# A change to a kernel

A Trainium2 kernel in Tile. Each change is traced through the code before it is run; then its result is given, and at the end why.

## The inputs

From the reference program:

~~~python
D_MODEL = 2048
BATCH = 1
SEQ = 256
DEPTH = 1
N_META = 16
CONV_CH = D_MODEL
CONV_WIDTH = 31
GLA_HEADS = 4
GLA_DK = D_MODEL // 2 // GLA_HEADS
GLA_DV = D_MODEL // GLA_HEADS
GLA_GATE_RANK = 16
GLA_TAU = 16.0
GLA_CHUNK = 64
PEER_HEADS = 8
PEER_NKEYS = 128
PEER_N = PEER_NKEYS * PEER_NKEYS
PEER_DK = 256
PEER_TOPK = 16
PEER_TOKEN_BLOCK = 128
EPS = 1e-6
COL_CONV = 2 * CONV_CH
COL_Q = GLA_HEADS * GLA_DK
COL_K = GLA_HEADS * GLA_DK
COL_V = GLA_HEADS * GLA_DV
COL_R = GLA_HEADS * GLA_DV
COL_A = GLA_GATE_RANK
COL_MERGE = 2 * D_MODEL
COL_TOTAL = COL_CONV + COL_Q + COL_K + COL_V + COL_R + COL_A + COL_MERGE
N_MEM = 256
N_MIXERS = 2
EXPAND = 2
INNER = EXPAND * D_MODEL
XA_HEADS = 4
XA_WIDTH = INNER // 4
XA_DIM = XA_WIDTH // XA_HEADS
MIX_WIDTH = INNER - XA_WIDTH
DN_HEAD_DIM = 128
DN_V_HEADS = MIX_WIDTH // DN_HEAD_DIM
DN_QK_HEADS = DN_V_HEADS // 2
DN_QK_WIDTH = DN_QK_HEADS * DN_HEAD_DIM
DN_CONV = 4
DN_CHUNK = 64
SB_HEAD_DIM = 128
SB_BLOCK = 128
def setup_inputs(seed=0):
    out = dict(first_inputs(seed))
    for name, value in second_inputs(seed + 1).items():
        if name != "x":
            out[name + "_2"] = value
    return out
def setup_inputs(seed=0):
    import zlib
    import numpy as np
    out = dict(_drawn_inputs(seed))
    spreads = {}
    factors = {'conv_ln_g': 2.966,
     'conv_ln_b': 3.087,
     'gla_norm_g': 3.449,
     'norm_g_2': 3.802,
     'mem_norm_g_2': 8.0,
     'xa_q_norm_g_2': 8.0,
     'xa_k_norm_g_2': 8.0,
     'dn_out_norm_g_2': 6.136}
    for name, (base, spread) in spreads.items():
        noise = np.random.default_rng([zlib.crc32(name.encode()), seed]).standard_normal(out[name].shape)
        drawn = base * np.exp(spread * noise) if base else spread * noise
        out[name] = __import__('jax').numpy.asarray(drawn.astype(out[name].dtype))
    for name, factor in factors.items():
        out[name] = (out[name] * factor).astype(out[name].dtype)
    return out
~~~

## The kernel

This version passes the check below. Parts that the changes do not touch are left out, as marked.

~~~python
import math
from collections import deque
from contextlib import ExitStack
import concourse.bass as bass
import concourse.tile as tile
from concourse import mybir
F32 = mybir.dt.float32
F32R = mybir.dt.float32r
I32 = mybir.dt.int32
U32 = mybir.dt.uint32
BF = mybir.dt.bfloat16
AF = mybir.ActivationFunctionType
OP = mybir.AluOpType
AX = mybir.AxisListType
PSUM = bass.MemoryType.PSUM
D = 2048
KT = D // 128
NT = 256
NM = 16
# ... lines 20 to 26 left out
class Background:
# ... lines 28 to 31 left out
    def add(self, gen, rate):
        self.work.append([gen, rate, 0.0])
        return self.work[-1]
    def tick(self, fine=False):
# ... lines 36 to 38 left out
        for w in list(self.work):
            w[2] += w[1] / 16.0 if fine else w[1]
            while w[2] >= 1.0:
                w[2] -= 1.0
                if next(w[0], StopIteration) is StopIteration:
# ... lines 44 to 46 left out
    def drain(self, item=None):
        self.busy = True
        for w in list(self.work):
            if item is None or w is item:
                for _ in w[0]:
                    pass
                self.work.remove(w)
        self.busy = False
def build(tc, I, out):
    nc = tc.nc
    V, S, T, G = nc.vector, nc.scalar, nc.tensor, nc.gpsimd
    ctx = ExitStack()
    with ctx:
        _build(tc, nc, V, S, T, G, ctx, I, out)
def _build(tc, nc, V, S, T, G, ctx, I, out):
    def pool(name, bufs=1, **kw):
        return tc.tile_pool(name=name, bufs=bufs, reuse_waits="tile", **kw)
    cst = ctx.enter_context(pool("cst"))
    hp = ctx.enter_context(pool("hp"))
    st = ctx.enter_context(pool("stream", bufs=2))
    sm = ctx.enter_context(pool("small", bufs=4))
    pxp = ctx.enter_context(ExitStack())
    xp = pxp.enter_context(pool("xp"))
    ps = ctx.enter_context(pool("ps", bufs=2, space=PSUM))
    def acc():
        return ps.tile([128, 512], F32, name="acc", tag="acc", bufs=4)
    def ptp():
        return ps.tile([128, 512], F32, name="tp", tag="tp", bufs=2)
    def pmm():
        return ps.tile([128, 512], F32, name="mm", tag="mm", bufs=2)
    bg = Background()
    HL = 4
    RW = 4
    HB = 10
# ... lines 81 to 96 stand in the diff
    tok = cst.tile([128, 2], F32, name="tok")
    iota_b = cst.tile([128, 128], BF, name="iota_b")
    ones = cst.tile([128, 128], F32, name="ones")
    lev0 = cst.tile([128, 128], F32, name="lev0")
    plv = ctx.enter_context(ExitStack())
    lev = plv.enter_context(pool("lev", side="right")).tile([128, 7, 128], F32, name="lev")
    prm = cst.tile([128, 128], F32, name="prm")
    half = cst.tile([128, 1], F32, name="half")
    xag = cst.tile([128, 5], F32, name="xag")
    with pool("setup") as su:
        jp = su.tile([128, 128], I32, name="jp")
        G.iota(jp, pattern=[[1, 128]], base=0, channel_multiplier=-1)
        col = su.tile([128, 128], I32, name="col")
        G.iota(col, pattern=[[1, 128]], base=0, channel_multiplier=0)
        row = su.tile([128, 128], I32, name="row")
        G.iota(row, pattern=[[0, 128]], base=0, channel_multiplier=1)
        V.tensor_scalar(ident, jp, 0.0, None, op0=OP.is_equal)
        V.tensor_scalar(triu, jp, 0.0, None, op0=OP.is_ge)
        upper = su.tile([128, 128], F32, name="upper")
        V.tensor_scalar(upper, jp, 0.0, None, op0=OP.is_gt)
        V.tensor_scalar(mneg, triu, 1.0, BIG, op0=OP.subtract, op1=OP.mult)
# ... lines 118 to 122 left out
        V.tensor_tensor(row, row, col, op=OP.bitwise_xor)
# ... lines 124 to 129 left out
        for n, a in enumerate((I["norm1_g"][0], I["conv_b"][0], I["conv_ln_g"][0], I["conv_ln_b"][0],
                               I["gla_norm_g"][0], I["norm_g_2"][0], I["mem_norm_g_2"], I["normf_g"])):
            nc.sync.dma_start(prows[n * 16:(n + 1) * 16, :], a.rearrange("(f p) -> f p", p=128))
        rows = su.tile([5, 128], F32, name="xrows")
        nc.gpsimd.dma_start(rows[0:2], I["xa_q_norm_g_2"].rearrange("o (f p) -> (o f) p", p=128))
        nc.gpsimd.dma_start(rows[2:4], I["xa_k_norm_g_2"].rearrange("o (f p) -> (o f) p", p=128))
        nc.gpsimd.dma_start(rows[4:5], I["dn_out_norm_g_2"])
        p = ptp()
        T.transpose(p[:, :128], prows, ident)
        V.tensor_copy(prm, p[:, :128])
        p = ptp()
        T.transpose(p[:, :5], rows, ident[:5, :5])
        V.tensor_copy(xag, p[:, :5])
        V.tensor_scalar(xag[:, 0:2], xag[:, 0:2], 1.0 / 16.0, None, op0=OP.mult)
    N1, CB, LG, LB, GN, NG, MG, FG = range(8)
    def pcol(v, f):
        return prm[:, v * 16 + f:v * 16 + f + 1]
    def split_store(hi, lo, src, scale=None):
        if scale is None:
            S.copy(hi, src)
            V.tensor_sub(lo, src, hi)
        else:
            S.activation(hi, src, AF.Copy, scale=scale)
            V.scalar_tensor_tensor(lo, src, scale, hi.bitcast(F32), op0=OP.mult, op1=OP.subtract)
    def load(src, shape):
        raw = st.tile([128] + shape, F32, name="raw", tag="raw", bufs=RW)
        if src is not None:
            nc.sync.dma_start(raw, src)
        return raw
    def split_tiles(shape):
        hi = st.tile([128] + shape, F32R, name="hi", tag="hi", bufs=HL)
        lo = st.tile([128] + shape, F32R, name="lo", tag="lo", bufs=HL)
        return hi, lo
    def stream(src, nk, n, tick=True):
        yield from halved(load(src, [nk, n]), nk, n, tick)
    def halved(raw, nk, n, tick=True):
        if tick:
            bg.tick()
        for f in range(2):
            hi, lo = split_tiles([nk // 2, n])
            split_store(hi, lo, raw[:, f * (nk // 2):(f + 1) * (nk // 2)])
            yield f * (nk // 2), hi, lo
    def mm3(o, lh, ll, rh, rl, start, stop):
        T.matmul(o, lhsT=lh, rhs=rh, start=start, stop=False)
        T.matmul(o, lhsT=lh, rhs=rl, start=False, stop=False)
        T.matmul(o, lhsT=ll, rhs=rh, start=False, stop=stop)
        if o.shape[-1] > 256:
            bg.tick(True)
        bg.tick(True)
    def proj_w(w, c0, xh, xl, nt, t0=0):
        a = [acc() for _ in range(2)]
        for kg in range(2):
            src = w[kg * 1024:(kg + 1) * 1024, c0:c0 + 256].rearrange("(k p) n -> p k n", p=128)
            for k0, hi, lo in stream(src, 8, 256):
                for f in range(2):
                    fs = slice(f * 128, (f + 1) * 128)
                    for kk in range(4):
                        k = kg * 8 + k0 + kk
# ... lines 188 to 198 stand in the diff
                        k = kg * 4 + k0 + kk
                        mm3(a[t], xh[:, k, ts], xl[:, k, ts], hi[:, kk], lo[:, kk], k == 0, k == nk - 1)
        return a
    def rsqrt(v, shape, wk=None):
        r = (wk or sm).tile(shape, F32, name="rs_r")
        u = (wk or sm).tile(shape, F32, name="rs_u")
        V.tensor_scalar(u.bitcast(I32), v.bitcast(I32), 1, None, op0=OP.logical_shift_right)
        V.tensor_scalar(r.bitcast(I32), u.bitcast(I32), -1.0, float(0x5F3759DF), op0=OP.mult, op1=OP.add)
        V.tensor_scalar(v, v, -0.5, None, op0=OP.mult)
        for _ in range(3):
            V.tensor_mul(u, r, r)
            V.tensor_mul(u, u, v)
            V.scalar_tensor_tensor(r, u, 1.5, r, op0=OP.add, op1=OP.mult)
        return r
    def rstd_of(ss, n, shape, wk=None):
        v = (wk or sm).tile(shape, F32, name="rs_v")
        V.tensor_scalar(v, ss, 1.0 / n, EPS, op0=OP.mult, op1=OP.add)
        return rsqrt(v, shape, wk)
    def square_sums(srcs, junk):
        ss = sm.tile([128, len(srcs)], F32, name="ssn")
        if any(n < 128 for _, n, _ in srcs):
            V.memset(ss, 1.0)
        for i, (x, n, _) in enumerate(srcs):
            S.activation(junk[:n], x, AF.Square, accum_out=ss[:n, i:i + 1])
        return ss
    def chunk(x, k):
        return x[:, k * 128:(k + 1) * 128]
    def norm_parts(buf, srcs, rs, gcol, xh, xl):
        bv = buf.rearrange("p (b t c) -> p b t c", b=2, t=2)
        def scale(q):
            for t, x in enumerate(srcs):
                S.activation(bv[:, q % 2, t], x[:, q * 512:(q + 1) * 512], AF.Copy, scale=rs[:, t:t + 1])
        scale(0)
        yield
        for k in range(KT):
            if k % 4 == 0 and k < 12:
                scale(k // 4 + 1)
            p = (ptp, pmm)[k % 2]()
            for t in range(2):
                T.transpose(p[:, t * 128:(t + 1) * 128], chunk(bv[:, k // 4 % 2, t], k % 4), ident)
            split_store(xh[:, k], xl[:, k], p[:, :NT], gcol(k))
            yield
    def along(wk, rs, toks, r=None):
        n = sum(n for _, n, _ in toks)
        if r is None:
            r = wk.tile([128, n], F32, name="rB", bufs=1)
        p = pmm()
        for i, (_, n, o) in enumerate(toks):
            dg = wk.tile([n, n], F32, name=f"dg{i}", bufs=1)
            V.tensor_scalar(dg, ident[:n, :n], rs[:n, i:i + 1], None, op0=OP.mult)
            T.matmul(p[:, o:o + n], lhsT=ones[:n], rhs=dg, start=True, stop=True)
        S.copy(r, p[:, :r.shape[1]])
        return r
    def heads_norm(wk, a, dst, scale):
        S.activation(dst, a, AF.Copy, scale=scale)
        q = wk.tile([128, 512], F32, name="hq", tag="hq")
        S.activation(q, dst, AF.Square)
        ss = sm.tile([128, 2], F32, name="ss2")
        V.tensor_reduce(ss, q.rearrange("p (h d) -> p h d", h=2), axis=AX.X, op=OP.add)
        r = rstd_of(ss, 256, [128, 2])
        for h2 in range(2):
            x = dst[:, h2 * 256:(h2 + 1) * 256]
            S.activation(x, x, AF.Copy, scale=r[:, h2:h2 + 1])
    def heads_T(src, dst, f0, g0):
        for f in range(4):
            p = ptp()
            for t in range(2):
                T.transpose(p[:, t * 128:(t + 1) * 128], src[t][:, f * 128:(f + 1) * 128], ident)
            S.activation(dst[:, f0 + f], p[:, :256], AF.Copy, scale=xag[:, g0 + f % 2:g0 + f % 2 + 1])
            yield
    def x_tiles(n=NT):
# ... lines 270 to 286 stand in the diff
    def zeros(x):
        z = cst.tile([128, 128], F32, name="zero", tag="zero", bufs=1)
        V.tensor_scalar(z.bitcast(I32), x.bitcast(I32), 0, None, op0=OP.bitwise_and)
        q = next(zq)
        nc.gpsimd.dma_start(table[:128 * 128 * NT].rearrange("(q p a b) o -> q p a (b o)", q=16, p=128, b=128)[q],
                            z[:, None, :].to_broadcast([128, 16, 128]))
        if q == 0:
            nc.gpsimd.dma_start(table[128 * 128 * NT:].rearrange("(p b) o -> p (b o)", p=2), z[:2])
    pgl = ctx.enter_context(ExitStack())
    gb = pgl.enter_context(pool("glb"))
    b = gb.tile([128, 8, NT], F32, name="b")
    bm = gb.tile([128, 8, NM], F32, name="bm")
    blast = gb.tile([128, 8, 2], F32, name="blast")
    eblast = gb.tile([128, 8], F32, name="eblast")
    it = 1.0 / 16.0
    pga = ctx.enter_context(ExitStack())
# ... lines 303 to 306 left out
    nc.sync.dma_start(wab[:16], I["w_alpha2"][0])
    nc.sync.dma_start(wab[16:17], I["b_alpha"])
    def log_decays():
        wah = ga.tile([128, KT, 16], F32R, name="wah")
        wal = ga.tile([128, KT, 16], F32R, name="wal")
        split_store(wah, wal, wa)
        p = pmm()
        for k in range(KT):
            mm3(p[:16, :NM + NT], wah[:, k], wal[:, k], xh[:, k], xl[:, k], k == 0, k == KT - 1)
        alow = ga.tile([17, NM + NT], F32, name="alow")
        V.memset(alow, 1.0)
        S.copy(alow[:16], p[:16, :NM + NT])
        yield
        la = [ga.tile([n, 1024], F32, name=f"la{n}_{o}") for n, o in ((NM, 0), (128, NM), (128, NM + 128))]
        for l, n, o in zip(la, (NM, 128, 128), (0, NM, NM + 128)):
            for c in range(2):
                cs = slice(c * 512, (c + 1) * 512)
                p = pmm()
# ... lines 325 to 327 left out
                S.activation(e, e, AF.Exp, scale=-1.0)
# ... lines 329 to 331 left out
        for c in range(2):
            for d in range(2):
                p = ptp()
# ... lines 335 to 339 left out
        p = ptp()
        for j in range(8):
            T.matmul(p[:, j * 16:(j + 1) * 16], lhsT=la[0][:, j * 128:(j + 1) * 128], rhs=triu[:NM, :NM],
                     start=True, stop=True)
        S.copy(bm, p[:, :128].rearrange("p (j t) -> p j t", j=8))
        V.tensor_scalar(blast[:, :, 0:1], bm[:, :, NM - 1:NM], it, None, op0=OP.mult)
# ... lines 346 to 349 left out
    pcw = ctx.enter_context(ExitStack())
    cw = pcw.enter_context(pool("cw", side="right")).tile([128, CW * 16], F32, name="cw")
    def conv_pools():
        s = ctx.enter_context(ExitStack())
        w = s.enter_context(pool("hgw", bufs=2, side="right"))
        return s, s.enter_context(pool("hg", side="right")), w
    def glu(hg, hgw, g, f0):
        th = []
        for a in proj_w(w_in, C_CONV + D + g * 256, xh, xl, NM + NT):
            x = hgw.tile([128, NM + NT], F32, name="th", bufs=2)
            S.activation(x, a, AF.Tanh, scale=0.5)
            th.append(x)
        for f, a in enumerate(proj_w(w_in, C_CONV + g * 256, xh, xl, NM + NT)):
            V.scalar_tensor_tensor(hg[:, 2 * g + f - f0, 14:], th[f], 1.0, a, op0=OP.add, op1=OP.mult)
    def taps(hg, f0, n):
        for f in range(f0, f0 + n):
            for j in range(CW):
                w = cw[:, j * 16 + f:j * 16 + f + 1]
                if j == 0:
                    V.tensor_scalar(ca[:, f], hg[:, f - f0, :NT], w, pcol(CB, f), op0=OP.mult, op1=OP.add)
# ... lines 370 to 374 left out
    hg = hgp.tile([128, FA, 14 + NM + NT], F32, name="hg")
    V.memset(hg[:, :, :14], 0.0)
    crows = I["conv_w"][0].rearrange("j (f p) -> (j f) p", p=128)
    p = ptp()
    for n in range(4):
        c = hgw.tile([124, 128], F32, name="crow")
        nc.gpsimd.dma_start(c, crows[n * 124:(n + 1) * 124])
        T.transpose(p[:, n * 124:(n + 1) * 124], c, ident[:124, :124])
    V.tensor_scalar(cw, p[:, :496], 0.5, None, op0=OP.mult)
    pot = phg.enter_context(pool("ot", side="right"))
    ot = pot.tile([128, KT, NT], F32, name="ot")
    bg.add(log_decays(), 1.2)
    for g in range(FA // 2):
        glu(hg, hgw, g, 0)
    bg.drain()
    pga.close()
    gp = pgl.enter_context(pool("gla"))
    gw = pgl.enter_context(pool("glaw", bufs=2))
    bg.add(taps(hg, 0, FA), 4.0)
    def gla_core(hd, kT, qT, vt, vm, rs):
        fd = slice(2 * hd, 2 * hd + 2)
        bb = b[:, fd]
        kk = kT[:, :, NM:]
        att = gp.tile([128, 2, 128], F32, name="att")
        p = pmm()
# ... lines 400 to 403 left out
        V.tensor_mul(att, p[:, :256].rearrange("p (c t) -> p c t", c=2),
                     ident[:, None, :].to_broadcast([128, 2, 128]))
        yield
        for lv in range(7):
# ... lines 408 to 420 left out
            S.activation(E, E, AF.Exp, scale=it)
# ... lines 422 to 424 left out
            p = pmm()
# ... lines 426 to 433 left out
        S.activation(qe, b[:, fd], AF.Exp, scale=it)
        V.tensor_mul(qe, qe, qT)
        kd = gp.tile([128, 2, NM + 128], F32, name="kd")
        for d in range(2):
            S.activation(kd[:, d, :NM], bm[:, 2 * hd + d], AF.Exp, scale=-it, bias=blast[:, 2 * hd + d, 0:1])
            S.activation(kd[:, d, NM:], b[:, 2 * hd + d, :128], AF.Exp, scale=-it, bias=blast[:, 2 * hd + d, 1:2])
        V.tensor_mul(kd, kd, kT[:, :, :NM + 128])
        yield
        kdm = gp.tile([NM, 256], F32, name="kdm")
        kd0 = gp.tile([128, 256], F32, name="kd0")
        for dst, n, o in ((kdm, NM, 0), (kd0, 128, NM)):
            p = ptp()
            for d in range(2):
                T.transpose(p[:n, d * 128:(d + 1) * 128], kd[:, d, o:o + n], ident)
# ... lines 448 to 450 left out
        for d in range(2):
            p = pmm()
# ... lines 453 to 455 left out
        for c in range(2):
            cs = slice(c * 128, (c + 1) * 128)
            po = ptp()
# ... lines 459 to 462 left out
            if c == 0:
                for d in range(2):
                    p = pmm()
                    T.matmul(p, lhsT=kd0[:, d * 128:(d + 1) * 128], rhs=vt[:, 0], start=True, stop=True)
                    V.scalar_tensor_tensor(St[:, d], St[:, d], eblast[:, 2 * hd + d:2 * hd + d + 1], p,
                                           op0=OP.mult, op1=OP.add)
                yield
            ss = sm.tile([128, 1], F32, name="ss")
            sq = gw.tile([128, 2, NT], F32, name="E")
            S.activation(sq.rearrange("p d t -> p (d t)"), po, AF.Square, accum_out=ss)
            r = rstd_of(ss, 512, [128, 1])
            V.scalar_tensor_tensor(rs[:, c], po, r, rs[:, c], op0=OP.mult, op1=OP.mult)
# ... lines 475 to 484 left out
    for hd in range(GH):
# ... lines 486 to 491 left out
        rs = gw.tile([128, 2, 512], F32, name="rs")
# ... lines 493 to 498 left out
        if core is not None:
            bg.drain(core)
# ... lines 501 to 508 left out
    bg.drain()
# ... lines 510 to 570 left out
    for cb in range(4):
# ... lines 572 to 581 left out
    bg.drain()
# ... lines 583 to 589 left out
    for cb in range(4):
        for t, a in enumerate(proj_a(w_in, 0, KT, C_G + cb * 512, xh, xl, NM)):
            S.activation(g1[:, t, cb * 512:(cb + 1) * 512], a, AF.Tanh, scale=0.5)
        zeros(g1[:, 0, cb * 512:cb * 512 + 128])
    bg.drain()
    pn2 = ctx.enter_context(ExitStack())
    n2 = pn2.enter_context(pool("norm2", side="right"))
    n2g = n2.tile([128, KT], F32, name="n2g")
    nc.gpsimd.dma_start(n2g, I["norm2_g"])
    ss4 = n2.tile([128, 2, 4], F32, name="ss4")
    mth = xp.tile([128, KT, NT], F32R, name="mth", tag="xh")
    mtl = xp.tile([128, KT, NT], F32R, name="mtl", tag="xl")
    with pool("ycw", bufs=2) as yw:
        for cb in range(4):
            cs = slice(cb * 512, (cb + 1) * 512)
            for t, a in enumerate(proj_a(I["w_conv_out"][0], 0, KT, cb * 512, ych, ycl)):
# ... lines 606 to 609 left out
            for k in range(cb * 4, cb * 4 + 4):
                p = ptp()
                for t in range(2):
                    T.transpose(p[:, t * 128:(t + 1) * 128], m[:, t, k * 128:(k + 1) * 128], ident)
                split_store(mth[:, k], mtl[:, k], p[:, :NT], half)
    pg1.close()
    pyc.close()
    hT = pn2.enter_context(pool("hT", side="right")).tile([128, KT, NT], F32, name="hT")
    for cb in range(4):
        cs = slice(cb * 512, (cb + 1) * 512)
        for t, a in enumerate(proj_a(I["w_out"][0], 0, KT, cb * 512, mth, mtl)):
            V.tensor_add(h[:, t, cs], h[:, t, cs], a)
            S.activation(n2.tile([128, 512], BF, name="junk", bufs=1), h[:, t, cs], AF.Square,
                         accum_out=ss4[:, t, cb:cb + 1])
        zeros(h[:, 0, cb * 512:cb * 512 + 128])
        for k in range(cb * 4, cb * 4 + 4):
            p = ptp()
            for t in range(2):
                T.transpose(p[:, t * 128:(t + 1) * 128], chunk(h[:, t], k), ident)
            S.activation(hT[:, k], p[:, :NT], AF.Copy, scale=n2g[:, k:k + 1])
    pmx.close()
    pxp.close()
    xp = ctx.enter_context(pool("xq"))
    xh, xl = x_tiles()
    for k in range(KT):
        split_store(xh[:, k], xl[:, k], hT[:, k])
    ss = n2.tile([128, 2], F32, name="ssq")
    V.tensor_reduce(ss, ss4, axis=AX.X, op=OP.add)
    rs2 = cst.tile([128, 2], F32, name="rs2")
    V.tensor_copy(rs2, rstd_of(ss, D, [128, 2]))
    rB2 = cst.tile([128, NT], F32, name="rB2")
    along(n2, rs2, [(None, 128, 0), (None, 128, 128)], rB2)
    pn2.close()
    pcw.close()
    plv.close()
    Vv = I["peer_v"][0]
    hid = tc.dram_tile([128 * 128, NT], F32, name="hid")
    ids = {}
    def fetch(dst, rows, ids):
        G.indirect_dma_start(out=dst, out_offset=None, in_=rows,
                             in_offset=bass.IndirectOffsetOnAxis(ap=ids.bitcast(U32), axis=0))
    mark = {}
    def hidden(e2):
        a = pmm()
        for e in range(2):
            for k0, hi, lo in stream(I["peer_u"][e2 * 2 + e], KT, 128, False):
                for kk in range(8):
                    k = k0 + kk
                    mm3(a[:, e * NT:(e + 1) * NT], hi[:, kk], lo[:, kk], xh[:, k], xl[:, k],
# ... lines 659 to 662 left out
        mark["V"] = V.tensor_tensor(g, a.rearrange("p (e t) -> p e t", e=2), rB2[:, None, :].to_broadcast([128, 2, NT]), op=OP.mult)
# ... lines 664 to 666 left out
    pix = ctx.enter_context(ExitStack())
    ixp = pix.enter_context(pool("ix"))
    ptk = ctx.enter_context(ExitStack())
    tkp = ptk.enter_context(pool("tk"))
    before = []
    def top16(vals, idx, src, work):
        V.max(vals[:, 0:8], src)
        V.max_index(idx[:, 0:8], vals[:, 0:8], src)
        V.match_replace(work, in_to_replace=vals[:, 0:8], in_values=src, imm_value=-3.0e38)
        V.max(vals[:, 8:16], work)
        V.max_index(idx[:, 8:16], vals[:, 8:16], work)
    def choose_head(hd, sc, ts):
# ... lines 679 to 707 left out
        for n, k in enumerate((4, 2)):
# ... lines 709 to 720 left out
        V.tensor_reduce(sg, ge, axis=AX.X, op=OP.add)
# ... lines 722 to 730 left out
        V.tensor_reduce(ii, eq, axis=AX.X, op=OP.add)
# ... lines 732 to 738 left out
        for i, t in enumerate(ts):
            for s in range(16):
                d = G.indirect_dma_start(
                    out=table, out_offset=bass.IndirectOffsetOnAxis(ap=idx[:, i, s:s + 1].bitcast(U32), axis=0),
                    in_=gts[:, i, s:s + 1], in_offset=None, compute_op=OP.add)
                for hd0, t0, d0 in before:
                    if hd0 == hd or t0 != t:
                        tc.declare_no_dep(d.ins, d0.ins, reason="other tokens, or other experts of a head")
                before.append((hd, t, d))
        yield
        for i in range(0, ns, 8):
# ... lines 750 to 753 left out
            ohs.append(oh)
# ... lines 755 to 758 left out
    def count_some():
        if not steps:
            steps.append(ptp())
        oh = ohs.popleft()
        for s in range(8):
            T.matmul(steps[0][:, :128], lhsT=oh[:, 1, s], rhs=oh[:, 0, s], start=len(steps) == 1, stop=len(steps) == 256)
            steps.append(s)
    def choose():
        age = 0
        for hd in range(8):
            while hd >= len(scs):
                yield
            for ts in ([0], [1]) if hd == 0 else ([0, 1],):
                for _ in choose_head(hd, scs[hd], ts):
                    yield
                    age = age + 1 if ohs else 0
                    if age > OL:
                        count_some()
                        age = OL
        while ohs:
            yield
# ... lines 780 to 803 stand in the diff
        raw = st.tile([128, 8, 2, 128], F32, name="raw", tag="raw", bufs=RW)
        nc.sync.dma_start(raw[:, :, 0], I["peer_k1"][0].rearrange("h n d -> n h d"))
        nc.sync.dma_start(raw[:, :, 1], I["peer_k2"][0].rearrange("h n d -> n h d"))
        rk = raw.rearrange("p h c d -> p (h c) d")
        for g in range(4):
            p = ptp()
            for j in range(4):
                T.transpose(p[:, j * 128:(j + 1) * 128], rk[:, g * 4 + j], ident)
            S.copy(kT[:, g * 4:g * 4 + 4], p.rearrange("p (j n) -> p j n", j=4))
        def scores(g, qT):
            p = pmm()
            for t in range(2):
                for j in range(2):
                    T.matmul(p[:, (t * 2 + j) * 128:(t * 2 + j + 1) * 128], lhsT=qT[:, j, t * 128:(t + 1) * 128],
                             rhs=kT[:, 2 * g + j], start=True, stop=True)
            sc = tkp.tile([128, 2, 2, 128], F32, name="sc", bufs=8)
            for t in range(2):
                S.activation(sc[:, t], p[:, t * 256:(t + 1) * 256].rearrange("p (j n) -> p j n", j=2), AF.Copy,
                             scale=rs2[:, t:t + 1])
            scs.append(sc)
            if g == 0:
                bg.add(choose(), CH)
        late = None
        for g in range(8):
            qT = pq.tile([128, 2, NT], F32, name="pqT", bufs=3)
            for f, a in enumerate(proj_w(I["peer_wq"][0], g * 256, xh, xl, NT)):
                S.copy(qT[:, f], a)
            if late is not None:
# ... lines 832 to 834 left out
    def compact(cnt):
        lists = [tc.dram_tile([257 * 128, 1], F32, name=f"lists{i}") for i in range(2)]
# ... lines 837 to 849 left out
        V.scalar_tensor_tensor(rank, rank, 2.0, late, op0=OP.mult, op1=OP.add)
# ... lines 851 to 856 left out
        V.tensor_scalar(both, far, 0.5, 0.25, op0=OP.subtract, op1=OP.mult)
# ... lines 858 to 862 left out
        keys = [tkp.tile([128, NR], F32, name=f"keys{i}", bufs=1) for i in range(2)]
        used = keys[1]
        V.tensor_scalar(used, cnt, 0.5, None, op0=OP.is_gt)
        cn = tkp.tile([128, 2], F32, name="cn", bufs=1)
        V.tensor_reduce(cn[:, 0:1], used, axis=AX.X, op=OP.add)
        V.tensor_mul(keys[0], used, evf[:, 0])
        own = tkp.tile([128, NR], F32, name="own", bufs=1)
        yield
        for r in range(NR // 8):
            r8 = slice(r * 8, r * 8 + 8)
            V.max(own[:, r8], keys[r % 2])
            if r < NR // 8 - 1:
                V.match_replace(keys[1 - r % 2], in_to_replace=own[:, r8], in_values=keys[r % 2], imm_value=0.0)
            if r % 4 == 3:
                yield
        p = pmm()
# ... lines 879 to 891 left out
        for x in range(2):
            G.indirect_dma_start(
                out=lists[x].rearrange("(p b) o -> p (b o)", b=128),
                out_offset=bass.IndirectOffsetOnAxis(ap=to[x].bitcast(U32), axis=1), in_=own, in_offset=None)
        yield
        yield
        p = pmm()
# ... lines 899 to 924 left out
    def weigh(e2, wp, ww, natural=False):
        wh = wp.tile([128, 2, NT], F32R, name="wh")
        wl = wp.tile([128, 2, NT], F32R, name="wl")
# ... lines 928 to 939 left out
        split_store(wh, wl, hq)
        return wh, wl
    def v_rows(e2, hf):
        raw = load(None, [2, 1024])
        for e in range(2):
            k = e2 * 2 + e
            fetch(raw[:, e], Vv.rearrange("e (h f) -> (e h) f", h=2), ids["v"][:, hf, k:k + 1])
        return raw
    def v_row(k):
        raw = load(None, [2, 1024])
        fetch(raw.rearrange("p h f -> p (h f)"), Vv, ids["h"][:, k:k + 1])
        return raw
    def add_row(a, e, w, hi, lo, start, stop):
        wh, wl = w
        for t in range(2):
            ts = slice(t * 128, (t + 1) * 128)
            for c in range(2):
                cs = slice(c * 512, (c + 1) * 512)
                mm3(a[t][c], wh[:, e, ts], wl[:, e, ts], hi[:, 0, cs], lo[:, 0, cs], start, stop)
    def take_values(a, hf):
        for t in range(2):
            for c in range(2):
                cs = slice(hf * 1024 + c * 512, hf * 1024 + (c + 1) * 512)
                V.tensor_add(h[:, t, cs], h[:, t, cs], a[t][c])
    def norm3(hf):
        parts = [(t, c, slice(c * 512, (c + 1) * 512)) for c in range(hf * 2, hf * 2 + 2) for t in range(2)]
        def squares(i):
            for t, c, cs in parts:
                S.activation(ptp(), h[:, t, cs], AF.Square, accum_out=ss3[:, i, t, c:c + 1])
        squares(0)
        for k in range(hf * 8, hf * 8 + 8):
            p = (ptp, pmm)[k % 2]()
            for t in range(2):
                T.transpose(p[:, t * 128:(t + 1) * 128], chunk(h[:, t], k), ident)
            split_store(xh2[:, k], xl2[:, k], p[:, :NT], ng3[:, k:k + 1])
            yield
        g = I["normf_g"]
        for t, c, cs in parts:
            if t == 0:
                nfb = n3.tile([128, 512], F32, name="nfb", bufs=1)
                nc.sync.dma_start(nfb, bass.AP(tensor=g.tensor, offset=g.offset + c * 512, ap=[[0, 128], [1, 512]]))
            V.tensor_mul(h[:, t, cs], h[:, t, cs], nfb)
        squares(1)
        yield
    pge = ctx.enter_context(ExitStack())
    gel = pge.enter_context(pool("gel", bufs=4))
    MEM, IX = 30, 55
    for e2 in range(NR // 2):
# ... lines 988 to 996 stand in the diff
        if e2 == IX:
            bg.drain()
            index_rows()
    bg.drain()
# ... lines 1001 to 1009 stand in the diff
            for hf in range(2):
                a = [[acc() for _ in range(2)] for _ in range(2)]
                rows = Vv.rearrange("(i p) f -> p i f", p=128)[:, e2 * 2:e2 * 2 + 2, hf * 1024:hf * 1024 + 1024]
                for e, hi, lo in halved(load(rows, [2, 1024]), 2, 1024):
# ... lines 1014 to 1035 stand in the diff
    for e2 in range(NP - LP):
        for e in range(2):
            for hf, hi, lo in halved(v_row(e2 * 2 + e), 2, 1024):
                add_row(a[hf], e, ws[e2], hi, lo, e2 == 0 and e == 0, False)
            if e == 0 and e2 + WA < NP:
                ws.append(weigh(e2 + WA, wp, ww))
    while len(ws) < NP:
        ws.append(weigh(len(ws), wp, ww))
    pww.close()
    pmk = ctx.enter_context(ExitStack())
    mkp = pmk.enter_context(pool("mk", side="right"))
    km = mkp.tile([128, 8, 256], F32, name="km")
    vm2 = mkp.tile([128, 2, 1024], F32, name="vm2")
    nc.sync.dma_start(km, kmd)
    nc.sync.dma_start(vm2, vmd)
    pn3 = ctx.enter_context(ExitStack())
    n3 = pn3.enter_context(pool("norm3", side="right"))
    ng3 = n3.tile([128, KT], F32, name="ng3")
    V.tensor_mul(ng3, prm[:, FG * 16:FG * 16 + 16], prm[:, NG * 16:NG * 16 + 16])
    xh2, xl2 = x_tiles()
# ... lines 1056 to 1062 stand in the diff
        take_values(a[hf], hf)
    bg.drain()
    pwt.close()
    pix.close()
    w2 = I["dn_w_in_2"][0]
    pxa = ctx.enter_context(ExitStack())
    xap = pxa.enter_context(pool("xa"))
    oxa = xap.tile([128, 2, 1024], F32, name="oxa")
    bg.fine = True
    def queries(wk, cb, qs):
        for t, (a, q) in enumerate(zip(proj_a(w2, 0, KT, Z_XQ + cb * 512, xh, xl), qs)):
            heads_norm(wk, a, q, rq[:, 1, t:t + 1])
    xh, xl = xh2, xl2
    pd = ctx.enter_context(ExitStack())
# ... lines 1077 to 1079 left out
    V.tensor_copy(og, xag[:, 4:5])
# ... lines 1081 to 1084 left out
    gcd = tc.dram_tile([VH, 2, 128], F32, name="gcd")
    rbd = tc.dram_tile([6, 8, 128], F32, name="rbd")
# ... lines 1087 to 1089 left out
    def later(n, work):
        for _ in range(n):
            yield
        yield from work
    def rates():
        ss = n3.tile([128, 2, 2], F32, name="ss3s")
        V.tensor_reduce(ss, ss3, axis=AX.X, op=OP.add)
        v = n3.tile([128, 2, 2], F32, name="rv")
        V.tensor_scalar(v[:, 0], ss[:, 0], 1.0 / D, EPS, op0=OP.mult, op1=OP.add)
        V.tensor_scalar(v[:, 1], v[:, 0], EPS, None, op0=OP.mult)
        V.scalar_tensor_tensor(v[:, 1], ss[:, 1], 1.0 / D, v[:, 1], op0=OP.mult, op1=OP.add)
        V.tensor_copy(rq, rsqrt(v, [128, 2, 2]))
        for _ in range(28):
            yield
        along(n3, rq[:, 1], [(None, 128, 0), (None, 128, 128)], rB3)
# ... lines 1105 to 1107 left out
    def decays(ds_):
        rws = I["dn_conv_w_2"][0].rearrange("j (f p) -> (j f) p", p=128)
        rows = []
        for n in range(2):
            rows.append(ds_.tile([96, 128], F32, name="drow"))
            nc.gpsimd.dma_start(rows[n], rws[n * 96:(n + 1) * 96])
        al = ds_.tile([128, 2, VH], F32, name="al", bufs=1)
        for n, a in enumerate((I["dn_a_log_2"], I["dn_dt_bias_2"])):
            nc.gpsimd.dma_start(al[:, n], bass.AP(tensor=a.tensor, offset=a.offset, ap=[[0, 128], [1, VH]]))
        wab = load(w2[:, Z_AB:Z_AB + 48].rearrange("(k p) n -> p k n", p=128), [KT, 48])
        yield
        wh, wl = split_tiles([KT, 48])
        split_store(wh, wl, wab)
# ... lines 1121 to 1130 left out
        p = ptp()
        for n in range(2):
            T.transpose(p[:, n * 96:(n + 1) * 96], rows[n], ident[:96, :96])
        V.tensor_copy(dcw, p[:, :192])
        yield
        p = pmm()
        for k in range(KT):
            mm3(p[:48, :NT], wh[:, k], wl[:, k], xh[:, k], xl[:, k], k == 0, k == KT - 1)
# ... lines 1139 to 1143 left out
        for t in range(2):
            p = ptp()
            T.transpose(p[:, :48], ab[:, t * 128:(t + 1) * 128], ident[:48, :48])
# ... lines 1147 to 1150 left out
            S.activation(e, e, AF.Exp, scale=-1.0)
# ... lines 1152 to 1155 left out
            gs.append(g)
            V.tensor_scalar(beta[:, t], p[:, VH:48], rq[:, 1, t:t + 1], None, op0=OP.mult)
            S.activation(beta[:, t], beta[:, t], AF.Tanh, scale=0.5)
            V.tensor_scalar(beta[:, t], beta[:, t], 0.5, 0.5, op0=OP.mult, op1=OP.add)
            yield
        for _ in range(6):
            yield
        for t in range(2):
            p = ptp()
# ... lines 1165 to 1169 left out
        p = ptp()
# ... lines 1171 to 1175 left out
    def attend(wk, qm, cb, qs):
        yield from heads_T(qs, qm, 0, 0)
        es, sums = [], []
        for t in range(2):
            p = pmm()
            for hd in range(2):
                for d in range(2):
                    T.matmul(p[:, hd * 256:(hd + 1) * 256], lhsT=qm[:, hd * 2 + d, t * 128:(t + 1) * 128],
                             rhs=km[:, (cb * 2 + hd) * 2 + d], start=(d == 0), stop=(d == 1))
            mx = sm.tile([128, 2], F32, name="mx")
            V.tensor_reduce(mx, p.rearrange("p (h m) -> p h m", h=2), axis=AX.X, op=OP.max)
            V.tensor_scalar(mx, mx, -1.0, None, op0=OP.mult)
            e = wk.tile([128, 512], F32, name="e")
            sm_ = sm.tile([128, 2], F32, name="sums")
            for hd in range(2):
                hs = slice(hd * 256, (hd + 1) * 256)
                S.activation(e[:, hs], p[:, hs], AF.Exp, bias=mx[:, hd:hd + 1], accum_out=sm_[:, hd:hd + 1])
            V.reciprocal(sm_, sm_)
            es.append(e)
            sums.append(sm_)
            yield
        yield
        for t in range(2):
            pe = ptp()
            for hd in range(2):
                for mt_ in range(2):
                    T.transpose(pe[:, (hd * 2 + mt_) * 128:(hd * 2 + mt_ + 1) * 128],
                                es[t][:, hd * 256 + mt_ * 128:hd * 256 + (mt_ + 1) * 128], ident)
            eT = wk.tile([128, 4, 128], F32, name="eT", bufs=1)
# ... lines 1205 to 1207 left out
            po = pmm()
            for hd in range(2):
                for mt_ in range(2):
                    T.matmul(po[:, hd * 256:(hd + 1) * 256], lhsT=eT[:, hd * 2 + mt_],
                             rhs=vm2[:, mt_, (cb * 2 + hd) * 256:(cb * 2 + hd + 1) * 256],
                             start=(mt_ == 0), stop=(mt_ == 1))
            V.tensor_tensor(oxa[:, t, cb * 512:(cb + 1) * 512].rearrange("p (h d) -> p h d", h=2),
# ... lines 1215 to 1218 left out
    w_o2 = I["w_out_2"][0]
# ... lines 1220 to 1235 left out
    class Group:
        pass
    def prepare(g, q):
# ... lines 1239 to 1244 left out
        p = pmm()
        for t in range(2):
            for j in range(4):
                sq = gp1.tile([128, 128], F32, name="sqn", bufs=1)
                S.activation(sq, q.kq[:, j // 2, j % 2, t * 128:(t + 1) * 128], AF.Square)
# ... lines 1250 to 1264 left out
        q.be = gp1.tile([128, 4], F32, name="be")
# ... lines 1266 to 1276 left out
    def delta(g, q, vT):
# ... lines 1278 to 1285 left out
        for t in range(2):
# ... lines 1287 to 1291 left out
            for j in range(4):
                S.activation(bv[:, j], p[:, j * 128:(j + 1) * 128], AF.Copy,
                             scale=beta[:, t, g * 4 + j:g * 4 + j + 1])
# ... lines 1295 to 1411 left out
        ks = tmp()
# ... lines 1413 to 1426 left out
    def wrap_up(q, zs):
        for t in range(2):
# ... lines 1429 to 1431 left out
            ss = gp2.tile([128, 4], F32, name="ss4")
# ... lines 1433 to 1458 left out
        for c, c0 in ((0, 1536), (1, 0)):
# ... lines 1460 to 1465 left out
    def values(g):
        vT = gp1.tile([128, 4, NT], F32, name="vT2", bufs=1)
        for v2 in range(2):
            c0 = 3072 + g * 512 + v2 * 256
# ... lines 1470 to 1482 left out
        for cb in range(4):
# ... lines 1484 to 1494 left out
        for _ in put_y([oxa[:, t, (g - 6) * 512:(g - 5) * 512] for t in range(2)], *y, None):
            pass
        return y
    with ExitStack() as pqt:
        wk = pqt.enter_context(pool("attq", bufs=2))
        qs = [[wk.tile([128, 512], F32, name=f"qn{cb}{t}", bufs=1) for t in range(2)] for cb in range(2)]
        qm = wk.tile([128, 4, 256], F32, name="qm", bufs=1)
        with pool("dset", bufs=2, side="right") as ds_:
# ... lines 1503 to 1507 left out
            bg.drain()
        pn3.close()
        wk = pqt.enter_context(pool("att", bufs=2))
        att = bg.add(attend(wk, qm, 0, qs[0]), 3.3)
        kq = keys_queries(0)
        bg.drain(att)
        bg.add(attend(wk, qm, 1, qs[1]), 3.3)
        vT = values(0)
        bg.drain()
# ... lines 1517 to 1519 left out
    for g in range(6):
# ... lines 1521 to 1538 left out
        else:
            bg.drain(end)
            project_out(g - 1, *y)
        if g < 5:
            bg.drain()
# ... lines 1544 to 1547 left out
    bg.drain(main)
    bg.add(wrap_up(q, zs), 1.5)
    project_out(7, *y)
    bg.drain()
    y = y_tiles()
    for _ in y_out(q, y):
# ... lines 1554 to 1560 left out
def kernel(**inputs):
# ... lines 1562 to 1579 left out
    for i, (shape, dtype) in enumerate(_OUTS):
        dt = _mybir.dt.from_np(_np.dtype(dtype))
        outs.append(nc.dram_tensor(f"out_{i}_dram", shape, dt, kind="ExternalOutput").ap())
# ... lines 1583 to 1586 left out
~~~

## The check

Each version is built for the chip and then run in the instruction-level simulator with its race detector on. The run must end, and the outputs must be finite and agree with the reference within bounds. A version can fail by a data race, a semaphore race, a deadlock, NaN or inf, wrong values, a read of memory that it has not written, or a refusal by the build. The simulator fills memory that was never written with NaN and refuses most reads of bytes that still belong to an earlier tile. Tile gives a tile its slot at its first write; tiles of one tag take their slots in the order in which the code first writes them, while other ready work may be reordered; a deadlock over slots is found when the kernel is built.

## Change 1, to the kernel above

~~~diff
--- before.py
+++ after.py
@@ -81,16 +81,13 @@
     CH = 1.4
     BG = 9
     NS = 106
-    WA, LP = 5, 6
+    WA, LP = 5, 5
     NR = 128
     OB, OL = 4, 3
+    h = hp.tile([128, 2, D], F32, name="h")
     pn1 = ctx.enter_context(ExitStack())
     nw1 = pn1.enter_context(pool("norm1"))
     meta = nw1.tile([NM, D], F32, name="meta", bufs=1)
-    nc.sync.dma_start(meta, I["meta_tokens"])
-    h = hp.tile([128, 2, D], F32, name="h")
-    for t in range(2):
-        nc.sync.dma_start(h[:, t], I["x"][0, t * 128:(t + 1) * 128, :])
     ident = cst.tile([128, 128], F32, name="ident")
     triu = cst.tile([128, 128], F32, name="triu")
     mneg = cst.tile([128, 128], F32, name="mneg")
@@ -188,11 +185,11 @@
                         mm3(a[f][:, :nt], hi[:, kk, fs], lo[:, kk, fs], xh[:, k, t0:t0 + nt], xl[:, k, t0:t0 + nt],
                             k == 0, k == KT - 1)
         return [x[:, :nt] for x in a]
-    def proj_a(w, r0, nk, c0, xh, xl, t0=0):
+    def proj_a(w, r0, nk, c0, xh, xl, t0=0, begun=None):
         a = [acc() for _ in range(2)]
         for kg in range(nk // 4):
             src = w[r0 + kg * 512:r0 + (kg + 1) * 512, c0:c0 + 512].rearrange("(k p) n -> p k n", p=128)
-            for k0, hi, lo in stream(src, 4, 512):
+            for k0, hi, lo in begun if begun and kg == 0 else stream(src, 4, 512):
                 for t in range(2):
                     ts = slice(t0 + t * 128, t0 + (t + 1) * 128)
                     for kk in range(2):
@@ -270,17 +267,81 @@
         a = xp.tile([128, KT, n], F32R, name="xh", tag="xh")
         b = xp.tile([128, KT, n], F32R, name="xl", tag="xl")
         return a, b
+    kmd = tc.dram_tile([128, 8, 256], F32, name="kmd")
+    vmd = tc.dram_tile([128, 2, 1024], F32, name="vmd")
+    def mem_tiles():
+        return [me.tile([128, KT, NT], F32R, name=n) for n in ("mh", "ml")] + [me.tile([128, 2], F32, name="mr")]
+    def memory(hook=None):
+        ss = me.tile([128, 2, 4], F32, name="ssq")
+        for hf in range(2):
+            raw = load(I["mem_T"][:, hf * 8:hf * 8 + 8], [8, NT])
+            if hook is not None:
+                hook(hf)
+            for k in range(8):
+                split_store(mh[:, hf * 8 + k], ml[:, hf * 8 + k], raw[:, k], pcol(MG, hf * 8 + k))
+                yield
+        for t in range(2):
+            x = load(I["mem_2"][0, t * 128:(t + 1) * 128, :], [D])
+            for q in range(4):
+                S.activation(acc(), x[:, q * 512:(q + 1) * 512], AF.Square, accum_out=ss[:, t, q:q + 1])
+            yield
+        s1 = me.tile([128, 2], F32, name="ssr")
+        V.tensor_reduce(s1, ss, axis=AX.X, op=OP.add)
+        V.tensor_copy(mr, rstd_of(s1, D, [128, 2]))
+        yield
+    wkv = I["mem_w_kv_2"][0]
     w_in = I["w_in"][0]
     xh, xl = x_tiles(NM + NT)
     toks = [(meta, NM, 0), (h[:, 0], 128, NM), (h[:, 1], 128, NM + 128)]
-    rB = along(nw1, rstd_of(square_sums(toks, nw1.tile([128, D], F32, name="junk")), D, [128, 3]), toks)
-    for k in range(KT):
-        p = (acc, ptp, acc, pmm)[k % 4]()
-        for x, n, o in toks:
-            T.transpose(p[:, o:o + n], chunk(x, k), ident[:n, :n])
-        xs = nw1.tile([128, NM + NT], F32, name="xs", bufs=3)
-        V.tensor_mul(xs, p[:, :NM + NT], rB)
-        split_store(xh[:, k], xl[:, k], xs, pcol(N1, k))
+    def norm1():
+        rs = rstd_of(square_sums(toks, nw1.tile([128, D], F32, name="junk")), D, [128, 3])
+        yield
+        rB = along(nw1, rs, toks)
+        yield
+        for k in range(KT):
+            p = (ptp, pmm)[k % 2]()
+            for x, n, o in toks:
+                T.transpose(p[:, o:o + n], chunk(x, k), ident[:n, :n])
+            xs = nw1.tile([128, NM + NT], F32, name="xs", bufs=3)
+            V.tensor_mul(xs, p[:, :NM + NT], rB)
+            split_store(xh[:, k], xl[:, k], xs, pcol(N1, k))
+            yield
+    def first_loads(hf):
+        if hf == 0:
+            return
+        nc.sync.dma_start(meta, I["meta_tokens"])
+        for t in range(2):
+            nc.sync.dma_start(h[:, t], I["x"][0, t * 128:(t + 1) * 128, :])
+    def mem_keys(wk, cb, mh, ml, mr, begun=None):
+        ks = []
+        for t, a in enumerate(proj_a(wkv, 0, KT, cb * 512, mh, ml, begun=begun)):
+            ks.append(wk.tile([128, 512], F32, name="kn", bufs=2))
+            heads_norm(wk, a, ks[-1], mr[:, t:t + 1])
+        yield
+        for hd in range(2):
+            km = wk.tile([128, 2, 256], F32, name="kms", bufs=1)
+            for f in range(2):
+                p = ptp()
+                for t in range(2):
+                    T.transpose(p[:, t * 128:(t + 1) * 128], chunk(ks[t], hd * 2 + f), ident)
+                S.activation(km[:, f], p[:, :256], AF.Copy, scale=xag[:, 2 + f:3 + f])
+            nc.scalar.dma_start(kmd[:, cb * 4 + hd * 2:cb * 4 + hd * 2 + 2], km)
+    with pool("mem0", side="right") as me, pool("kvw0", side="right") as kvw:
+        mh, ml, mr = mem_tiles()
+        for _ in memory(first_loads):
+            pass
+        bg.add(norm1(), 1.6)
+        keys = mem_keys(kvw, 1, mh, ml, mr)
+        next(keys)
+        for cb in range(2):
+            for t, a in enumerate(proj_a(wkv, 0, KT, 1024 + cb * 512, mh, ml)):
+                vm2 = kvw.tile([128, 512], F32, name="vn", bufs=2)
+                S.activation(vm2, a, AF.Copy, scale=mr[:, t:t + 1])
+                nc.scalar.dma_start(vmd[:, t, cb * 512:(cb + 1) * 512], vm2)
+            if cb == 0:
+                for _ in keys:
+                    pass
+        bg.drain()
     pn1.close()
     table = tc.dram_tile([(128 * 128 + 1) * NT, 1], F32, name="table")
     zq = iter(range(16))
@@ -780,24 +841,6 @@
             count_some()
         yield
         yield from compact(steps[0][:, :128])
-    kmd = tc.dram_tile([128, 8, 256], F32, name="kmd")
-    vmd = tc.dram_tile([128, 2, 1024], F32, name="vmd")
-    def memory():
-        ss = me.tile([128, 2, 4], F32, name="ssq")
-        for hf in range(2):
-            raw = load(I["mem_T"][:, hf * 8:hf * 8 + 8], [8, NT])
-            for k in range(8):
-                split_store(mh[:, hf * 8 + k], ml[:, hf * 8 + k], raw[:, k], pcol(MG, hf * 8 + k))
-                yield
-        for t in range(2):
-            x = load(I["mem_2"][0, t * 128:(t + 1) * 128, :], [D])
-            for q in range(4):
-                S.activation(acc(), x[:, q * 512:(q + 1) * 512], AF.Square, accum_out=ss[:, t, q:q + 1])
-            yield
-        s1 = me.tile([128, 2], F32, name="ssr")
-        V.tensor_reduce(s1, ss, axis=AX.X, op=OP.add)
-        V.tensor_copy(mr, rstd_of(s1, D, [128, 2]))
-        yield
     ctx.enter_context(tc.manual_schedule(engines={mybir.EngineType.PE}))
     with pool("pq") as pq:
         kT = pq.tile([128, 16, 128], F32, name="pkT")
@@ -988,9 +1031,7 @@
         if e2 == MEM:
             pme = ctx.enter_context(ExitStack())
             me = pme.enter_context(pool("mem", side="right"))
-            mh = me.tile([128, KT, NT], F32R, name="mh")
-            ml = me.tile([128, KT, NT], F32R, name="ml")
-            mr = me.tile([128, 2], F32, name="mr")
+            mh, ml, mr = mem_tiles()
             bg.add(memory(), 0.75)
         for _ in hidden(e2):
             bg.tick()
@@ -1001,9 +1042,17 @@
     pge.close()
     ptk.close()
     pwt = ctx.enter_context(ExitStack())
-    wp = pwt.enter_context(pool("wt", bufs=7))
+    wp = pwt.enter_context(pool("wt", bufs=6))
     pww = pwt.enter_context(ExitStack())
     ww = pww.enter_context(pool("wtw", bufs=2))
+    pbe = ctx.enter_context(ExitStack())
+    be = pbe.enter_context(pool("begun", side="right"))
+    raw = load(wkv[0:512, 0:512].rearrange("(k p) n -> p k n", p=128), [4, 512])
+    begun = []
+    for f in range(2):
+        hi, lo = (be.tile([128, 2, 512], F32R, name=f"{n}{f}") for n in ("bh", "bl"))
+        split_store(hi, lo, raw[:, f * 2:f * 2 + 2])
+        begun.append((f * 2, hi, lo))
     with tc.If(nc.values_load(ids["n"][0:1, 0:1]) > NS * 128):
         for e2 in range(NR // 2):
             w = weigh(e2, wp, ww, True)
@@ -1014,22 +1063,10 @@
                     add_row(a, e, w, hi, lo, e == 0, e == 1)
                 take_values(a, hf)
     ws = [weigh(e2, wp, ww) for e2 in range(WA)]
-    wkv = I["mem_w_kv_2"][0]
     with pool("kvw", side="right") as kvw:
-        ks = []
-        for cb in range(2):
-            for t, a in enumerate(proj_a(wkv, 0, KT, cb * 512, mh, ml)):
-                ks.append(kvw.tile([128, 512], F32, name="kn", bufs=4))
-                heads_norm(kvw, a, ks[-1], mr[:, t:t + 1])
-        for cb in range(2):
-            for t, a in enumerate(proj_a(wkv, 0, KT, 1024 + cb * 512, mh, ml)):
-                vm2 = kvw.tile([128, 512], F32, name="vn")
-                S.activation(vm2, a, AF.Copy, scale=mr[:, t:t + 1])
-                nc.scalar.dma_start(vmd[:, t, cb * 512:(cb + 1) * 512], vm2)
-            km = kvw.tile([128, 4, 256], F32, name="kms")
-            for _ in heads_T(ks[cb * 2:cb * 2 + 2], km, 0, 2):
-                pass
-            nc.scalar.dma_start(kmd[:, cb * 4:cb * 4 + 4], km)
+        for _ in mem_keys(kvw, 0, mh, ml, mr, begun):
+            pass
+    pbe.close()
     pme.close()
     a = [[[ptp() for _ in range(2)], [pmm() for _ in range(2)]], [[acc() for _ in range(2)] for _ in range(2)]]
     NP = NS // 2
@@ -1056,7 +1093,7 @@
     ss3 = n3.tile([128, 2, 2, 4], F32, name="ss3")
     for hf in range(2):
         if hf == 1:
-            bg.add(norm3(0), 1.0)
+            bg.add(norm3(0), 1.4)
         for e2 in range(NP - LP, NP):
             for e, hi, lo in halved(v_rows(e2, hf), 2, 1024):
                 add_row(a[hf], e, ws[e2], hi, lo, False, e2 == NP - 1 and e == 1)
~~~

### Trace

1. The diff, hunk by hunk.
- Constants: `LP` goes 6 to 5. `h` is allocated before `norm1`, and the loads of `meta` and `h` leave this spot.
- `proj_a` takes `begun`, an iterable that replaces the first `stream`.
- `kmd`, `vmd`, `memory` move up. New are `mem_tiles`, the generator `norm1`, `first_loads`, `mem_keys`, and an early block with right-side pools `mem0` and `kvw0`.
- The old definitions of `kmd`, `vmd`, `memory` go.
- At `MEM`, `mem_tiles()` replaces three tile lines.
- `wt` goes from 7 to 6 buffers. A right-side pool `begun` holds four split tiles.
- The late key/value block becomes `mem_keys(kvw, 0, ..., begun)`.
- `norm3` has rate 1.4 instead of 1.0.

2. Moved loads. `first_loads(0)` returns; `first_loads(1)` issues the DMAs into `meta`, `h[:, 0]` and `h[:, 1]`. `memory` calls the hook for hf 0 and 1, and `for _ in memory(first_loads): pass` runs it to the end before `bg.add(norm1(), 1.6)`. The first printed reader is `square_sums(toks, ...)` inside `norm1`, which executes only at a later tick. All writes are traced ahead of the reads, so Tile has the dependency to order.

3. Names at the early block. Does `memory` find `me`, `mh`, `ml`, `mr`? `with pool("mem0", side="right") as me` binds `me`, then `mh, ml, mr = mem_tiles()` binds the rest in `_build`'s scope, and the generator body runs afterwards. `pcol(MG, ...)` reads `prm`, copied in the setup block. `xag`, read by `mem_keys`, is written there too. `wkv` is bound above. `norm1` reads `xh, xl`, bound by `x_tiles(NM + NT)`, and `bg.drain()` finishes it before any rebinding. Every name has a writer.

4. PSUM in the early block. `memory` writes eight `acc()` tiles with Square as a dump; nobody reads them, so each frees after its write. `proj_a` then takes two `acc` banks per call out of four, freed when `heads_norm` or the `vn` activation reads them. `norm1` now uses only `ptp` and `pmm` where it formerly rotated `acc` as well. Could a tick inside `mm3` disturb an open group? The Trainium skill's PSUM page says a `first_mm` clears bits over the 2 KiB bank and quadrants it writes; the transposes of `norm1` go to `tp` and `mm` banks, while the open groups sit in `acc`. They share no bank.

5. Can slots deadlock there? `norm1` step k writes one `ptp` or `pmm`, consumes it with `V.tensor_mul(xs, p[:, :NM + NT], rB)`, then yields. The `ptp` tiles of `mem_keys` come in after its `yield`, where no tick is called. Each of these `ptp` and `pmm` tiles has its reader traced before the next step of its generator, so no holder needs a later tile. The generator has 18 yields. Three `proj_a` calls give 12 coarse ticks at 1.6, 19.2 in all, and `bg.drain()` finishes any rest before `pn1.close()`. This closes.

6. Are all of `kmd` and `vmd` written? The early block runs `mem_keys(..., 1, ...)`: hd 0 writes `kmd[:, 4:6]`, hd 1 `kmd[:, 6:8]`. The late one with cb 0 writes 0:2 and 2:4. `vmd` gets columns 0:512 and 512:1024 for t 0 and 1, from weight columns 1024 and 1536, as in the removed block. Full coverage precedes `nc.sync.dma_start(km, kmd)`.

7. Values of the keys. The removed `heads_T(..., km, 0, 2)` placed feature block f (0..3) with scale `xag[:, 2 + f % 2]`. The new code takes `chunk(ks[t], hd * 2 + f)` with scale `xag[:, 2 + f:3 + f]` for f in 0..1 and stores block `cb * 4 + hd * 2 + f`. For hd 1, f 1 that is block 3 with column 3, the same as f = 3 before. `kn` with two buffers holds the two tiles of one cb. `kms` has one buffer, so hd 1's write waits on the DMA of hd 0, a reuse that Tile orders. Values agree.

8. `begun`. The preload takes `wkv[0:512, 0:512]` as [4, 512]. Entries are (0, hi, lo) and (2, hi, lo), each tile [128, 2, 512]. `stream(src, 4, 512)` at kg 0, c0 0 yields k0 0 and 2 with the same shape. Inside, kk runs 0..1, giving k = 0..3, and kg 1 goes on at k = 4. The conditional applies to the whole iterable, so kg 1..3 stream normally. The early calls pass `begun=None`. The tiles have four separate names `bh0`, `bl0`, `bh1`, `bl1`, so none overwrites another. They live until `pbe.close()`, after `mem_keys` is exhausted. The right side closes `kvw`, `begun`, `mem` in reverse order of opening.

9. `wt` with 6 buffers. NP = 53, NP - LP = 48. `ws` starts with 0..4. At e2 = 0 `weigh(5)` is traced between e 0 and e 1: live are 0..5, six. At e2 = 20, `weigh(25)` takes the slot of 19, whose last `add_row` came one trip before. At e2 = 47, `weigh(52)` makes 47..52 live, six, and 47 is read once more by e = 1. Does a seventh ever appear? The `while len(ws) < NP` finds 53 and adds none. The tail reads 48..52, five tiles still held. In the `If`, each `w` is used before the next trip. Six suffice.

10. Accumulation limits. The main loop covers pairs 0..47 with start only at the first, and the tail covers 48..52 with stop at `e2 == NP - 1 and e == 1`. All 106 rows enter each half once. The tail runs hf 0, then `take_values(a[0], 0)`, then adds `norm3(0)`, whose `ptp`/`pmm` tiles take banks already read. Rate 1.4 alters only how early steps come; `bg.drain()` completes them. `norm3(0)` touches columns 0:1024 of `h`, `take_values(a[1], 1)` columns 1024:2048.

11. Space early, bytes per partition: stream 65536, `xp` 34816, `h` 16384, `mem0` about 32.9K, `kvw0` 4096 + 2048 + 2048 + 4096 = 12288, `norm1` about 22K, `lev` 3584, constants about 5K. That is about 190 KiB, against roughly 208 KiB usable by the Trainium skill's SBUF page.

12. Space late. Growth at `kvw`: `begun` +16384, `wt` -4096, `kvw` from 16384 (`kn` 8192, `hq` 2048, `vn` 2048, `kms` 4096) to 8192. Net +4096. Known parts: stream 65536 + `h` 16384 + `xq` 32768 + `wt` 24576 + `mem` 32768 + `begun` 16384 + `kvw` 8192 = 196608, or 192 KiB. The constants, `ix` and `wtw` come on top; the tiles of `ix` and `wtw` are in omitted lines, so the total cannot be formed. About 16 KiB stay for them, and this is the one question left open.

13. Weighing. Ordering, names, indices, slots and banks all close. The riskiest new access is the late read of the preloaded `bh`/`bl` tiles as `rhs`; it closes by `begun.append((f * 2, hi, lo))` matching the k0 of `stream`, with `pbe.close()` after the last use. The remaining doubt is a build refusal for space near `kvw`. The forecast is a pass.

Verdict before the run: it passes the check (chance of passing: 83 in 100).

### Result

The version passed the check. It also gave the right result on a Trainium2 chip.

## Why change 1 passed

A near version deadlocked:

~~~text
DeadlockException: Deadlock detected!
Tile nfb_32092 (needed by I-32093, InstDMACopy from kernel.py::1019) is waiting for a slot of tag 'nfb' (without tag= or offset=, a tile's tag is its name) of pool 'norm3' (bufs=1); all of that tag's slots are held by nfb_32088.
Tile wh_31529 (needed by I-31546, InstTensorCopy from kernel.py::146) is waiting for a slot of tag 'wh' (without tag= or offset=, a tile's tag is its name) of pool 'wt' (bufs=5); all of that tag's slots are held by wh_31182, wh_31273, wh_31364, wh_31455, wh_31510.
[cut]
~~~

From that version to this one:

~~~diff
--- before.py
+++ after.py
@@ -82,5 +82,5 @@
     BG = 9
     NS = 106
-    WA, LP = 4, 6
+    WA, LP = 5, 5
     NR = 128
     OB, OL = 4, 3
@@ -319,8 +319,12 @@
             heads_norm(wk, a, ks[-1], mr[:, t:t + 1])
         yield
-        km = wk.tile([128, 4, 256], F32, name="kms")
-        for _ in heads_T(ks, km, 0, 2):
-            pass
-        nc.scalar.dma_start(kmd[:, cb * 4:cb * 4 + 4], km)
+        for hd in range(2):
+            km = wk.tile([128, 2, 256], F32, name="kms", bufs=1)
+            for f in range(2):
+                p = ptp()
+                for t in range(2):
+                    T.transpose(p[:, t * 128:(t + 1) * 128], chunk(ks[t], hd * 2 + f), ident)
+                S.activation(km[:, f], p[:, :256], AF.Copy, scale=xag[:, 2 + f:3 + f])
+            nc.scalar.dma_start(kmd[:, cb * 4 + hd * 2:cb * 4 + hd * 2 + 2], km)
     with pool("mem0", side="right") as me, pool("kvw0", side="right") as kvw:
         mh, ml, mr = mem_tiles()
@@ -1039,5 +1043,5 @@
     ptk.close()
     pwt = ctx.enter_context(ExitStack())
-    wp = pwt.enter_context(pool("wt", bufs=5))
+    wp = pwt.enter_context(pool("wt", bufs=6))
     pww = pwt.enter_context(ExitStack())
     ww = pww.enter_context(pool("wtw", bufs=2))
@@ -1090,5 +1094,5 @@
     for hf in range(2):
         if hf == 1:
-            bg.add(norm3(0), 1.0)
+            bg.add(norm3(0), 1.4)
         for e2 in range(NP - LP, NP):
             for e, hi, lo in halved(v_rows(e2, hf), 2, 1024):
~~~

The most fragile place is the `wt` pool, where two constants meet one slot count. In the row loop `weigh(e2 + WA, wp, ww)` is written before the second row of `e2` is read, so `WA` + 1 tiles are live. The tail `range(NP - LP, NP)` runs once for `hf` 0 and again for `hf` 1, so all `LP` tiles stay held until the second pass. The slots must cover `LP`; the larger of `WA` + 1 and `LP` is enough for both phases. Whether fewer than `WA` + 1 would also serve the loop depends on lines of `weigh` that are not printed.

In this version the counts are 6 and 5, with `bufs=6`. In the near version they were 5 and 6, with `bufs=5`. There NP is 53 and the tail reads pairs 47 to 52. Pair 52 has to take the slot of pair 47, whose last read is in the `hf` 1 pass, behind the `hf` 0 read of pair 52 on the hand-ordered PE. That is a cycle.

The message fits: five `wh` tiles are held and `wh_31529` waits. The ids 31182, 31273, 31364 and 31455 step by 91, as loop trips do; 31510 and 31529 follow more closely, as in the closing `while`. They are likely pairs 47 to 52. The `nfb` line is likely a knock-on. The slot rule comes from the code and the message. The kernel before the change had seven slots for a need of six.

The trace in hindsight. The forecast was right. Step 9 decided it: with NP 53 it counts six live tiles in the loop, none added by the `while`, and five held through the tail, against six slots. Step 13 names the `bh`/`bl` read as the riskiest access, while the near run shows the `wt` slots were the tight place; step 9 had already closed them. Step 12 left space open because the tiles of `ix` and `wtw` were left out; its 196608 bytes and net 4096 recount correctly, and the finished build settles that doubt. Step 11 likewise estimates the constants. The tick count in step 5 leaves out the fine ticks of `mm3`, whose gating lines are not printed, but `bg.drain()` makes the count immaterial.

To carry over. When a change cuts a pool's `bufs` or alters a look-ahead and a tail that share it, count the live tiles in both phases: on a hand-ordered engine, a tail that runs twice over the same tiles holds all of them until its second pass, so the slots must cover that count, and the larger of the two counts is safe for both.
